# A change to a kernel

A Trainium2 kernel in raw Bass. Each change is traced through the code before it is run; then its result is given, and at the end why.

## The inputs

From the reference program:

~~~python
D_MODEL = 1024
BATCH = 1
SEQ = 256
DEPTH = 1
N_BRANCH = 4
BRANCH_WIDTH = 512
RWKV_HEADS = 8
RWKV_HEAD_DIM = BRANCH_WIDTH // RWKV_HEADS
RWKV_DECAY_RANK = 64
RWKV_ICL_RANK = 64
RWKV_VALUE_RANK = 32
RWKV_GATE_RANK = 128
RWKV_LNX_EPS = 64e-5
HGRN_HEADS = 4
HGRN_HEAD_DIM = BRANCH_WIDTH // HGRN_HEADS
MLSTM_HEADS = 4
MLSTM_HEAD_DIM = BRANCH_WIDTH // MLSTM_HEADS
CHUNK = 64
LRU_BLOCKS = 8
LRU_BLOCK_DIM = BRANCH_WIDTH // LRU_BLOCKS
LRU_C = 8.0
CONV_WIDTH = 4
N_EXPERTS = 32
TOP_K = 4
D_EXPERT = 1024
SWIGLU_LIMIT = 7.0
SWIGLU_ALPHA = 1.702
EXPERT_BLOCK = 128
D_PLE = 256
LN_EPS = 1e-5
NORM_EPS = 1e-6
DEEPNORM_ALPHA = (2 * DEPTH) ** 0.25
DEEPNORM_BETA = (8 * DEPTH) ** -0.25
RWKV_SPLITS = (BRANCH_WIDTH, BRANCH_WIDTH, BRANCH_WIDTH, RWKV_DECAY_RANK, RWKV_ICL_RANK, RWKV_GATE_RANK)
RWKV_COLS = 3 * BRANCH_WIDTH + RWKV_DECAY_RANK + RWKV_ICL_RANK + RWKV_GATE_RANK
HGRN_COLS = 4 * BRANCH_WIDTH
MLSTM_COLS = 4 * BRANCH_WIDTH + 2 * MLSTM_HEADS
def setup_inputs(seed=0):
    out = dict(first_inputs(seed))
    for name, value in second_inputs(seed + 1).items():
        if name != "x":
            out[name + "_2"] = value
    return out
def setup_inputs(seed=0):
    import zlib
    import numpy as np
    out = dict(_drawn_inputs(seed))
    spreads = {}
    factors = {'rwkv_w2': 2.7,
     'rwkv_lnx_b': 3.67,
     'mlstm_conv_b': 3.399,
     'mlstm_i_bias': 200.0,
     'lru_bx': 7.214,
     'lru_ba': 8.0,
     'expert_b_gu': 4.614,
     'expert_b_down': 3.439,
     'ev_a_q_norm_2': 8.0,
     'ev_a_k_norm_2': 8.0,
     'od_c_q_norm_2': 8.0,
     'od_c_k_norm_2': 8.0,
     'od_c_sinks_2': 8.0,
     'od_d_scale_2': 3.005}
    for name, (base, spread) in spreads.items():
        noise = np.random.default_rng([zlib.crc32(name.encode()), seed]).standard_normal(out[name].shape)
        drawn = base * np.exp(spread * noise) if base else spread * noise
        out[name] = jnp.asarray(drawn.astype(out[name].dtype))
    for name, factor in factors.items():
        out[name] = (out[name] * factor).astype(out[name].dtype)
    return out
~~~

## The kernel

This version passes the check below. Parts that the changes do not touch are left out, as marked.

~~~python
from contextlib import ExitStack
import numpy as np
import concourse.bass as bass
from concourse import mybir
F32 = mybir.dt.float32
ALU = mybir.AluOpType
ACT = mybir.ActivationFunctionType
AX = mybir.AxisListType
P = 128
T1 = 256
META = 16
T2 = T1 + META
# ... lines 13 to 22 left out
RC = 16
# ... lines 24 to 94 left out
def constants():
    i = np.arange(P)
    c = {}
    c["eye"] = np.eye(P)
# ... lines 99 to 113 left out
    t = np.arange(T1)
    every = np.ones((P, 1))
    c["restart_rwkv"] = every * (t % RC != 0)
    c["restart_row"] = every * (t != 0)
    pair, tm, col_pair, col_tm = i // RC % 4, i % RC, i[:64] // RC, i[:64] % RC
# ... lines 119 to 124 left out
    levels = [np.eye(P)]
# ... lines 126 to 147 left out
    return {k: np.ascontiguousarray(v, dtype=np.float32) for k, v in c.items()}
CONST_SETS = {"all": ["eye", "ones", "ones_pair"],
# ... lines 150 to 154 left out
              "ret": ["rot", "cos", "sin", "ret_q", "ret_k"], "ret_heads": ["ret_mask", "head_gather", "head_spread"],
              "odd": ["swa_mask", "pool_inv", "pair_gather", "pair_spread"]}
class Signal:
    def __init__(self, sem, count=0):
        self.sem, self.posts, self.takes, self.turn, self.turn_post = sem, count, count, None, None
# ... lines 160 to 162 left out
    def post(self):
        self.posts += 1
        return self.sem, 1
    def take(self, n=1):
        self.takes += n
        return self.sem, self._value(self.takes, self.turn)
    def posted(self):
        return self.sem, self._value(self.posts, self.turn_post)
# ... lines 171 to 173 left out
    def begin(self, i, per, posts=False):
        if posts:
            self.turn_post, self._p0 = (i, per), self.posts
        else:
            self.turn, self._t0 = (i, per), self.takes
    def end(self, times, posts=False):
        if posts:
            per, self.turn_post = self.turn_post[1], None
            assert self.posts - self._p0 == per, (self.sem, "posts", self.posts - self._p0, per)
            self.posts = self._p0 + per * times
# ... lines 184 to 187 left out
def counters(signals):
    return [(q.posts, q.takes) for q in signals]
def set_counters(signals, saved):
    for q, (posts, takes) in zip(signals, saved):
        q.posts, q.takes = posts, takes
class Weights:
    def __init__(self, ring, loaded, used):
        self.ring, self.loaded, self.used, self.at, self.pending, self.turn = ring, loaded, used, 0, None, None
    def take(self, pe, n=1):
        chunk, place = divmod(self.at, CHUNK_TILES)
        slot = chunk % SLOTS
        assert place + n <= CHUNK_TILES
        if place == 0:
            uses = chunk // SLOTS + 1
            if self.turn is not None:
                uses = self.turn[0] * self.turn[1] + uses
            pe.wait_ge(self.loaded[slot], uses * 16)
            assert self.pending is None
            if chunk:
                self.pending = (chunk - 1) % SLOTS
        self.at += n
        return self.ring[:, slot, place * P:(place + n) * P]
# ... lines 210 to 215 left out
def recycle(K):
    K.spare += [(s.sem, s.posts) for s in K.counts if s.takes in (s.start, s.posts)]
    K.counts = []
def matmul(K, out, lhsT, rhs, start, stop, signal=None):
    ins = K.nc.tensor.matmul(out, lhsT, rhs, start=start, stop=stop)
    if signal is not None:
        ins.then_inc(*signal.post())
    elif K.weights.pending is not None:
        ins.then_inc(K.weights.used[K.weights.pending], 1)
        K.weights.pending = None
    return ins
def stream_linear(K, pe, n_out, x, k_tiles, tokens, ready, free, banks=(0, 1, 2, 3), side=None, x_ready=None):
# ... lines 228 to 247 left out
def linker(eng, chain):
    def then(ins):
        ins.then_inc(*chain.post())
        eng.wait_ge(*chain.posted())
    return then
class Norm:
    def __init__(self, K, st, name, x, out, lhsT, count, eps, mean=True, whole=False, banks=(4, 5)):
        self.K, self.x, self.out, self.lhsT, self.count, self.eps, self.mean, self.whole = \
# ... lines 256 to 290 left out
    def dve(self, dve, chain, last):
        K, c = self.K, 1.0 / self.count
        if self.mean:
            dve.drain().then_inc(*self.given.post())
            if self.whole:
                dve.wait_ge(*self.summed.take())
                dve.tensor_scalar(self.rstd[:, :], K.bank[self.banks[0]][:, 0:self.t], c, None, ALU.mult).then_inc(*chain.post())
                dve.wait_ge(*chain.posted())
                mean = self.rstd[:, :].rearrange("p (a t) -> p a t", a=1).to_broadcast([P, self.n, self.t])
                dve.tensor_tensor(out=self.out, in0=self.x, in1=mean, op=ALU.subtract).then_inc(*chain.post())
            else:
                parts = self._parts()
                dve.wait_ge(*self.summed.take(len(parts)))
                for b, i, m in parts:
                    dve.scalar_tensor_tensor(out=flat(self.out[:, i:i + m, :]), in0=K.bank[b][:, 0:m * self.t], scalar=-c,
                                             in1=flat(self.x[:, i:i + m, :]), op0=ALU.mult, op1=ALU.add).then_inc(*chain.post())
            dve.wait_ge(*chain.posted())
# ... lines 308 to 313 left out
        for b, i, m in parts:
# ... lines 315 to 317 left out
            ins.then_inc(*(self.var if (b, i, m) == parts[-1] else chain).post())
        dve.wait_ge(*self.root.take())
        dve.reciprocal(self.rstd[:, :], self.rstd[:, :]).then_inc(*chain.post())
        dve.wait_ge(*chain.posted())
# ... lines 322 to 325 left out
class HeadNorm:
    def __init__(self, K, st, name, n, squares, gather, spread, count, sum_bank, banks):
        self.K, self.n, self.squares, self.gather_by, self.spread_by, self.count, self.sum_bank, self.banks = \
            K, n, squares, gather, spread, count, sum_bank, banks
        self.rows = st.enter_context(K.nc.sbuf_tensor(name + "_head_rms", [HEAD_ROWS, T2], F32))
        self.squared, self.gathered, self.var, self.root, self.inverse, self.ready, self.free, self.chain = \
# ... lines 332 to 359 left out
def end_stage(K):
# ... lines 361 to 369 left out
        act.drain().then_inc(K.stage_done, 1)
        act.wait_ge(K.stage_done, 3 * n)
    @K.block.vector
    def _(dve):
        dve.drain().then_inc(K.stage_done, 1)
        dve.wait_ge(K.stage_done, 3 * n)
    @K.block.gpsimd
    def _(pool):
        pool.wait_ge(K.stage_done, 3 * n)
def load_constants(K, st, name):
    out = {}
    for c in CONST_SETS[name]:
        out[c] = st.enter_context(K.nc.sbuf_tensor(f"c_{name}_{c}", [P, K.const_dram[c].shape[1]], F32))
    load(K, [(out[c][:, :], K.const_dram[c]) for c in CONST_SETS[name]])
    return out
def load(K, pairs):
    @K.block.gpsimd
    def _(pool):
        for dst, src in pairs:
            pool.dma_start(dst, src).then_inc(K.small_loaded, 16)
    K.small_loads += len(pairs)
def log_sigmoid(K, st, name, x, out):
    a = st.enter_context(K.nc.sbuf_tensor(name + "_abs", list(x.shape), F32))
# ... lines 393 to 396 left out
    def act_log(act, chain):
        act.wait_ge(*abs_ready.take())
        act.activation(a[:, :], a[:, :], ACT.Exp, scale=-1.0).then_inc(*chain.post())
        act.wait_ge(*chain.posted())
# ... lines 401 to 406 left out
def rwkv_branch(K):
    nc, block, bank, col = K.nc, K.block, K.bank, K.col
    T = T1
    y = K.y_branch[:, 0]
    with ExitStack() as st:
        def sb(name, shape):
            return st.enter_context(nc.sbuf_tensor("rwkv_" + name, shape, F32))
        con = load_constants(K, st, "rwkv")
        w2a2, g2 = sb("w2a2", [P, W]), sb("g2", [P, W])
        load(K, [(w2a2[:, :], K.dram["rwkv_w2a2"]), (g2[:, :], K.dram["rwkv_g2"])])
        loads = 16 * K.small_loads
# ... lines 418 to 425 stand in the diff
        with ExitStack() as middle:
            tw, sg, av, lw, kk, nrm, en = (middle.enter_context(nc.sbuf_tensor("rwkv_" + n, shape, F32)) for n, shape in (
                ("tanh_w", [64, T]), ("sig_g", [P, T]), ("a", [P, 4, T]), ("log_w", [P, 4, T]), ("kk", [P, 4, T]),
                ("kk_norm", [P, 4, T]), ("exp_neg", [P, 4, T])))
        bonus = sq
# ... lines 431 to 487 left out
        def _(dve):
# ... lines 489 to 507 left out
                ins = dve.tensor_tensor_scan(out=lsum[:, q, :], data0=con["restart_rwkv"][:, :], data1=lw[:, q, :],
                                             initial=0.0, op0=ALU.mult, op1=ALU.add)
                then(ins)
            dve.tensor_tensor(out=lprev[:, :, :], in0=lsum[:, :, :], in1=lw[:, :, :], op=ALU.subtract).then_inc(*sums_ready.post())
            for q in range(4):
                then(dve.tensor_scalar(kk[:, q, :], k[:, q, :], col("rwkv_k_k", q), None, ALU.mult))
# ... lines 514 to 520 stand in the diff
            then(dve.reciprocal(nrm[:, :, :], nrm[:, :, :]))
            then(dve.tensor_tensor(out=nrm[:, :, :], in0=kk[:, :, :], in1=nrm[:, :, :], op=ALU.mult))
            dve.wait_ge(*exps_ready.take())
            then(dve.scalar_tensor_tensor(out=at[:, :, :], in0=nrm[:, :, :], scalar=-1.0, in1=lprev[:, :, :], op0=ALU.mult, op1=ALU.mult))
            then(dve.tensor_tensor(out=bt[:, :, :], in0=nrm[:, :, :], in1=av[:, :, :], op=ALU.mult))
            then(dve.tensor_tensor(out=bt[:, :, :], in0=bt[:, :, :], in1=en[:, :, :], op=ALU.mult))
            then(dve.tensor_tensor(out=rt[:, :, :], in0=r, in1=ew[:, :, :], op=ALU.mult))
            then(dve.tensor_tensor(out=kk[:, :, :], in0=r, in1=kt[:, :, :], op=ALU.mult))
# ... lines 529 to 534 left out
            then(dve.tensor_tensor(out=kt[:, :, :], in0=kt[:, :, :], in1=en[:, :, :], op=ALU.mult))
# ... lines 536 to 538 left out
        rwkv_chunks(K, st, con, ops, ew, y)
# ... lines 540 to 557 left out
def rwkv_chunks(K, st, con, ops, ew, y):
    nc, block, bank = K.nc, K.block, K.bank
    NCH, R = T1 // RC, 64
    def sb(name, shape):
        return st.enter_context(nc.sbuf_tensor("rwkv_" + name, shape, F32))
    cur = sb("chunk", [P, 5, R])
    xar = sb("ar_by_pair", [P, 2, 4 * (R + RC)])
    state = sb("state", [P, 4, 64])
    mt_b, mt_k, m_b = sb("mt_b", [P, 2, R]), sb("mt_k", [P, 2, R]), sb("m_b", [P, R])
# ... lines 567 to 569 left out
    x1, x2, x4, x8 = (sb(n, [P, R]) for n in ("x1", "x2", "x4", "x8"))
    rhs, u, y_rows = sb("rhs", [P, 64]), sb("u", [P, 64]), sb("y_rows", [P, 64])
    to_pe, to_dve, rows_ready, rows_sb, y_sb, y_turned, y_done, chain = (
        new_signal(K, "rwc_" + n) for n in ("for_tensor", "for_vector", "rows_ready", "rows_sb", "y_rows", "y_turned", "y_done", "chain"))
    rows_too = rows_sb.reader()
    halves = (slice(0, 64), slice(64, P))
    eye = K.con["eye"]
    def product(out, lhsT, rhs, start=True, stop=True):
        for h in halves:
            ins = nc.tensor.matmul(out(h), lhsT(h), rhs(h), start=start, stop=stop)
        return ins
    def gate():
# ... lines 582 to 610 stand in the diff
            product(lambda h: bank[1][h, 0:R], lambda h: m2[h, :], lambda h: x1[h, :])
            product(lambda h: bank[2][h, 0:R], lambda h: m2t[h, :], lambda h: m2[h, :])
            product(lambda h: bank[3][h, 0:R], lambda h: m2[h, :], lambda h: m2t[h, :]).then_inc(*to_dve.post())
            v = lambda h: rows_vbk[h, 0, :]
            product(lambda h: bank[6][h, 0:64], lambda h: mt_k[h, 0, :], v, False, True).then_inc(*to_dve.post())
            product(lambda h: bank[7][h, 0:64], lambda h: mt_k[h, 1, :], v, False, False)
            growth = lambda h: bank[5][h, 0:256]
            by = lambda x: lambda h: x[h, :, :].rearrange("p a v -> p (a v)")
            pe.wait_ge(*to_pe.take())
            gate()
            product(lambda h: bank[0][h, 0:R], lambda h: m4t[h, :], lambda h: m4[h, :])
            product(lambda h: bank[1][h, 0:R], lambda h: m4[h, :], lambda h: x2[h, :]).then_inc(*to_dve.post())
            product(growth, lambda h: rows_vbk[h, 2, :], by(v_by), True, False)
# ... lines 624 to 636 stand in the diff
            for q in (to_pe, rows_sb, y_sb):
                q.end(NCH)
    @block.scalar
    def _(act):
        with act.Fori(0, NCH) as i:
            rows_ready.begin(i, 1)
            y_turned.begin(i, 2)
            y_done.begin(i, 1, posts=True)
            act.wait_ge(*rows_ready.take())
            act.activation(rows_vbk[:, :, :].rearrange("p a v -> p (a v)"), bank[3][:, 0:192], ACT.Copy).then_inc(*rows_sb.post())
            act.wait_ge(*y_turned.take())
            act.activation(y_rows[:, :], bank[7][:, 0:64], ACT.Copy).then_inc(*y_sb.post())
            act.wait_ge(*y_turned.take())
            act.activation(y[:, :, bass.ds(i * RC, RC)], bank[4][:, 0:64].rearrange("p (a t) -> p a t", a=4), ACT.Copy)\
               .then_inc(*y_done.post())
            rows_ready.end(NCH)
            y_turned.end(NCH)
            y_done.end(NCH, posts=True)
    @block.vector
    def _(dve):
        then = linker(dve, chain)
        then(dve.memset(xar[:, :, :], 0.0))
        then(dve.memset(state[:, :, :], 0.0))
# ... lines 660 to 676 stand in the diff
            dve.wait_ge(*rows_too.take())
            dve.tensor_tensor(out=v_by[:, :, :], in0=by_pair(rows_vbk[:, 0, :]), in1=pair, op=ALU.mult)
            dve.tensor_tensor(out=x1[:, :], in0=mt_b[:, 0, :], in1=con["rwkv_one"][:, :], op=ALU.add)
            dve.wait_ge(*to_dve.take())
            dve.tensor_copy(m2[:, :], bank[0][:, 0:R])
            dve.tensor_copy(m2t[:, :], bank[1][:, 0:R]).then_inc(*to_pe.post())
            dve.wait_ge(*to_dve.take())
            dve.tensor_tensor(out=x2[:, :], in0=x1[:, :], in1=bank[1][:, 0:R], op=ALU.add)
            dve.tensor_copy(m4[:, :], bank[2][:, 0:R])
            dve.tensor_copy(m4t[:, :], bank[3][:, 0:R]).then_inc(*to_pe.post())
            dve.wait_ge(*to_dve.take())
            dve.tensor_copy(rhs[:, :], bank[6][:, 0:64])
# ... lines 689 to 703 stand in the diff
        dve.wait_ge(*y_done.posted())
def hgrn_branch(K):
    nc, block, bank, col = K.nc, K.block, K.bank, K.col
    T = T1
    y = K.y_branch[:, 1]
    with ExitStack() as st:
        def sb(name, shape):
            return st.enter_context(nc.sbuf_tensor("hgrn_" + name, shape, F32))
        con = load_constants(K, st, "hgrn")
# ... lines 713 to 721 left out
        v_ready, v_free, inputs = new_signal(K, "hg_v_ready"), new_signal(K, "hg_v_free"), new_signal(K, "hg_inputs")
# ... lines 723 to 729 left out
        def _(pe):
            stream_linear(K, pe, 12, lambda kt: K.x[:, kt, 0:T], DT, T, z_ready, z_free)
            stream_tokens(K, pe, lambda kt: K.x[:, kt, :], [(0, P), (P, P)], 4, v_ready, v_free, (4, 5))
            for level in range(9):
                pe.wait_ge(*level_ready.take())
                if level < 8:
                    for h in range(4):
                        for b in range(2):
                            at = h * T + b * P
                            ins = nc.tensor.matmul(bank[(2 * h + b) // 4 + 2 * (level % 2)][:, (2 * h + b) % 4 * P:(2 * h + b) % 4 * P + P],
                                                   kl[:, at:at + P], ql[:, at:at + P], start=True, stop=True)
# ... lines 741 to 746 left out
            for h in range(4):
                o = bank[4 + h // 2][:, h % 2 * T:(h % 2 + 1) * T]
                cols = slice(h * P, (h + 1) * P)
# ... lines 750 to 755 left out
        def _(act):
# ... lines 757 to 764 left out
            act.activation(flat(k[:, :, :]), flat(f[:, :, :]), ACT.Sigmoid, scale=-1.0).then_inc(*inputs.post())
# ... lines 766 to 787 left out
        def _(dve):
# ... lines 789 to 792 left out
            dve.wait_ge(*inputs.take())
# ... lines 794 to 835 left out
def mlstm_branch(K):
    nc, block, bank, col = K.nc, K.block, K.bank, K.col
    T = T1
    y = K.y_branch[:, 2]
    with ExitStack() as st:
        def sb(name, shape):
            return st.enter_context(nc.sbuf_tensor("mlstm_" + name, shape, F32))
        con = load_constants(K, st, "mlstm")
        wg, gb = sb("w_gates", [P, DT, 8]), sb("gate_bias", [4, 2])
        load(K, [(wg[:, :, :], K.dram["mlstm_w_gates"]), (gb[:, :], K.dram["mlstm_gate_bias"])])
# ... lines 846 to 867 left out
        def _(pe):
            def side(n):
                if n == 3:
                    pe.wait_ge(K.small_loaded, loads)
                    for f in range(2):
                        for kt in range(DT):
                            ins = nc.tensor.matmul(bank[6 + f][0:4, 0:T], wg[:, kt, 4 * f:4 * f + 4], K.x[:, kt, 0:T],
                                                   start=kt == 0, stop=kt == DT - 1)
                        ins.then_inc(*gate_ready.post())
            stream_linear(K, pe, 12, lambda kt: K.x[:, kt, 0:T], DT, T, z_ready, z_free, side=side)
            pe.wait_ge(*rows_ready.take())
            for b in range(2):
                nc.tensor.transpose(bank[2][:, 4 * b:4 * b + 4], gs[:, b * P:(b + 1) * P], K.con["eye"][0:4, 0:4])
# ... lines 881 to 884 left out
            stream_tokens(K, pe, lambda kt: K.x[:, kt, :], [(0, P), (P, P)], 4, v_ready, v_free, (0, 1))
# ... lines 886 to 978 left out
def lru_branch(K):
    nc, block, bank, col = K.nc, K.block, K.bank, K.col
    T = T1
    y = K.y_branch[:, 3]
    with ExitStack() as st:
        def sb(name, shape):
            return st.enter_context(nc.sbuf_tensor("lru_" + name, shape, F32))
        wx = sb("wx_wa", [P, 8, P])
        load(K, [(wx[:, :, :], K.dram["lru_w"])])
# ... lines 988 to 1000 left out
        def _(pe):
            def gate(j):
                if j >= 4:
                    pe.wait_ge(*g_free.take())
                nc.tensor.matmul(bank[4 + j % 4][:, 0:T], wx[:, j, :], xc[:, j % 4, :], start=True, stop=True).then_inc(*g_ready.post())
            def side(n):
# ... lines 1007 to 1009 left out
                if n >= 12:
                    gate(n - 12)
            stream_linear(K, pe, 8, lambda kt: K.x[:, kt, 0:T], DT, T, z_ready, z_free, side=side)
            for j in range(4, 8):
                gate(j)
# ... lines 1015 to 1060 left out
def merge(K):
    nc, block, bank, col = K.nc, K.block, K.bank, K.col
    T = T1
    with ExitStack() as st:
        def sb(name, shape):
            return st.enter_context(nc.sbuf_tensor("merge_" + name, shape, F32))
        gate, prod = sb("gate", [P, 2, T]), sb("product", [P, 2, T])
# ... lines 1068 to 1092 left out
        def _(act):
            for i in range(4 * DT):
# ... lines 1095 to 1097 left out
                act.activation(gate[:, i % 2, :], bank[i % 2][:, 0:T], ACT.Sigmoid).then_inc(*g_sb.post())
# ... lines 1099 to 1101 left out
        def _(dve):
            then = linker(dve, link)
            for i in range(4 * DT):
# ... lines 1105 to 1108 left out
                dve.tensor_tensor(out=dst, in0=bank[2 + i % 2][:, 0:T], in1=gate[:, i % 2, :], op=ALU.mult).then_inc(*b_free.post())
# ... lines 1110 to 1127 left out
def router_and_ple(K):
    nc, block, bank = K.nc, K.block, K.bank
    T = T1
    with ExitStack() as st:
        def sb(name, shape):
            return st.enter_context(nc.sbuf_tensor("router_" + name, shape, F32))
        rw, rb = sb("w", [P, DT, NE]), sb("bias", [P, NE])
        p_in, bd = sb("p", [P, 2, T]), sb("b_down", [NE, D])
        load(K, [(rw[:, :, :], K.dram["router_w"]), (rb[:, :], K.dram["router_b"]), (p_in[:, :, :], K.dram["p"]),
# ... lines 1137 to 1143 left out
        con = load_constants(K, st, "router")
# ... lines 1145 to 1161 left out
                        ins = nc.tensor.transpose(bank[4 + half][:, k * P:(k + 1) * P], K.x[:, 4 * half + k, b * P:(b + 1) * P], K.con["eye"][:, :])
# ... lines 1163 to 1165 left out
            nc.tensor.matmul(bank[6][:, 0:NE], con["before"][:, :], K.chosen[:, 0, 0:NE], start=True, stop=True)
            nc.tensor.matmul(bank[6][:, NE:2 * NE], K.con["ones"][:, :], K.chosen[:, 0, 0:NE], start=True, stop=False)
            nc.tensor.matmul(bank[6][:, NE:2 * NE], con["before"][:, :], K.chosen[:, 1, 0:NE], start=False, stop=True)
# ... lines 1169 to 1173 left out
                ins = nc.tensor.transpose(bank[4][0:NE, b * P:(b + 1) * P], K.gates_rows[:, b, 0:NE], K.con["eye"][:, :])
# ... lines 1175 to 1232 left out
def experts(K):
    nc, block, bank = K.nc, K.block, K.bank
    T, S, HW = T1, SLOTS_SMALL, D // 2
    with ExitStack() as st:
        def sb(name, shape):
            return st.enter_context(nc.sbuf_tensor("expert_" + name, shape, F32))
        con = load_constants(K, st, "experts")
        bgu = sb("b_gu", [NE, 2 * D])
        load(K, [(bgu[:, :], K.dram["expert_b_gu"])])
# ... lines 1242 to 1246 left out
        gate, sg, h = sb("gate_part", [P, 4, HW]), sb("sigmoid", [P, 4, HW]), sb("hidden", [P, 4, HW])
# ... lines 1248 to 1252 left out
        assert K.weights.at % (CHUNK_TILES * SLOTS) == 0
        LINKS = 6
        rows = (slice(0, S), slice(S, 2 * S))
        def both(eng, i, signals, body):
            tokens = eng.value_load(K.load_of[0:1, bass.ds(i, 1)], min_val=0, max_val=T)
            saved, at, pending = counters(signals), K.weights.at, K.weights.pending
# ... lines 1259 to 1262 left out
            if eng is nc.tensor:
                K.weights.at, K.weights.pending = at, pending
# ... lines 1265 to 1288 left out
        def _(pe):
            eye = K.con["eye"][:, :]
# ... lines 1291 to 1296 left out
            def turn_next(pe):
                pe.wait_ge(*xs_sb.take())
                for j in range(4):
                    ins = nc.tensor.transpose(bank[4][:, j * P:(j + 1) * P], xs[:, j * P:(j + 1) * P], eye)
                ins.then_inc(*xt_ready.post())
            def few(pe):
# ... lines 1303 to 1307 left out
                for b in range(2):
                    nc.tensor.transpose(bank[2][:, b * P:(b + 1) * P], spread[:, b, :, :].rearrange("p a s -> p (a s)"), eye)
                gather_next(pe)
                pe.wait_ge(*h_ready.take())
                for j in range(4):
                    ins = nc.tensor.transpose(bank[5][:, j * P:(j + 1) * P], h[:, 0, j * P:(j + 1) * P], eye)
# ... lines 1314 to 1322 left out
            def many(pe):
# ... lines 1324 to 1331 left out
                for b in range(2):
                    for k in range(DT):
                        ins = nc.tensor.transpose(bank[2 * b + k // 4][:, k % 4 * P:(k % 4 + 1) * P], h[:, 2 * b + k // 4, k % 4 * P:(k % 4 + 1) * P], eye)
# ... lines 1335 to 1344 left out
            with pe.Fori(0, NE) as i:
                for q, n in taken:
                    q.begin(i, n)
# ... lines 1348 to 1352 left out
            K.weights.at += EXPERT_TILES * (NE - 1)
        @block.scalar
        def _(act):
# ... lines 1356 to 1358 left out
            def few(act):
                act.wait_ge(*gate_sb.take())
                act.activation(sg[:, 0, :], gate[:, 0, :], ACT.Sigmoid, scale=1.702).then_inc(*sig_ready.post())
# ... lines 1362 to 1366 left out
            def many(act):
                act.wait_ge(*gate_sb.take())
                act.activation(flat(sg[:, :, :]), flat(gate[:, :, :]), ACT.Sigmoid, scale=1.702).then_inc(*sig_ready.post())
# ... lines 1370 to 1380 left out
            with act.Fori(0, NE) as i:
                for q, n in taken:
                    q.begin(i, n)
# ... lines 1384 to 1387 left out
        def _(dve):
# ... lines 1389 to 1391 left out
            def even_out(dve, before):
                while link.posts < before + LINKS:
                    dve.memset(pad[:, link.posts - before:link.posts - before + 1], 0.0).then_inc(*link.post())
# ... lines 1395 to 1398 left out
            def select_next(dve, e):
                dve.tensor_copy(sel[:, :], K.con["eye"][0:NE, e].to_broadcast([NE, P])).then_inc(*sel_ready.post())
            def few(dve, e, after):
                before = link.posts
# ... lines 1403 to 1408 left out
                dve.tensor_scalar(gate[:, 0, :], bank[0][:, :], 7.0, None, ALU.min).then_inc(*gate_sb.post())
                dve.wait_ge(*sig_ready.take())
                then(dve.tensor_tensor(out=gate[:, 0, :], in0=gate[:, 0, :], in1=sg[:, 0, :], op=ALU.mult))
                dve.wait_ge(*up_ready.take())
                then(dve.tensor_scalar(h[:, 0, :], bank[1][:, :], 7.0, -7.0, ALU.min, ALU.max))
                dve.scalar_tensor_tensor(out=h[:, 0, :], in0=h[:, 0, :], scalar=1.0, in1=gate[:, 0, :], op0=ALU.add, op1=ALU.mult)\
# ... lines 1415 to 1425 left out
            def many(dve, e, after):
                before = link.posts
# ... lines 1428 to 1430 left out
                for n in range(4):
                    ins = dve.tensor_scalar(gate[:, n, :], bank[n][:, :], 7.0, None, ALU.min)
                ins.then_inc(*gate_sb.post())
                dve.wait_ge(*sig_ready.take())
                then(dve.tensor_tensor(out=flat(gate[:, :, :]), in0=flat(gate[:, :, :]), in1=flat(sg[:, :, :]), op=ALU.mult))
# ... lines 1436 to 1439 left out
                dve.scalar_tensor_tensor(out=flat(h[:, :, :]), in0=flat(h[:, :, :]), scalar=1.0, in1=flat(gate[:, :, :]), op0=ALU.add, op1=ALU.mult)\
# ... lines 1441 to 1452 left out
            pick_next(dve, slice(0, 1))
            select_next(dve, slice(0, 1))
            dve.wait_ge(*gathered.take())
            dve.tensor_copy(xs[:, :], bank[3][:, :]).then_inc(*xs_sb.post())
            with dve.Fori(0, NE) as i:
                e, after = bass.ds(i, 1), bass.ds(i + 1, 1)
                for q, n in taken:
                    q.begin(i, n)
                link.begin(i, LINKS, posts=True)
# ... lines 1462 to 1465 left out
                link.end(NE, posts=True)
    end_stage(K)
def second_norm(K):
    nc, block, bank, col = K.nc, K.block, K.bank, K.col
    with ExitStack() as st:
        ln = Norm(K, st, "l2", K.acc[:, :, :], K.acc[:, :, :], K.con["ones"][:, :], D, 1e-5, whole=True)
        link, normed = new_signal(K, "l2_dve_chain"), new_signal(K, "l2_normed")
        load(K, [(K.x[:, :, 0:META], K.dram["meta"])])
# ... lines 1474 to 1476 left out
        def _(pe):
            for j in range(DT):
                for b in range(2):
                    ins = nc.tensor.transpose(bank[j // 2][:, j % 2 * T1 + b * P:j % 2 * T1 + (b + 1) * P], K.moe[:, b, j * P:(j + 1) * P],
                                              K.con["eye"][:, :])
# ... lines 1482 to 1509 left out
        self.K = K
# ... lines 1511 to 1540 left out
def swiglu(K, gain, layer, last=False):
    nc, block, bank = K.nc, K.block, K.bank
    T = T2
    name = f"{gain[:4]}_{layer}"
    with ExitStack() as st:
        def sb(n, shape):
            return st.enter_context(nc.sbuf_tensor(name + n, shape, F32))
# ... lines 1548 to 1591 left out
class Attention:
    def __init__(self, K, st, name, q, k, v, mask, out, sink=None):
        self.K, self.q, self.k, self.v, self.mask, self.out, self.sink = K, q, k, v, mask, out, sink
        sb = lambda n, s: st.enter_context(K.nc.sbuf_tensor(name + n, s, F32))
# ... lines 1596 to 1598 left out
        self.s_ready, self.max_ready, self.e_ready, self.p_ready, self.t_ready, self.pt_ready, self.o_ready, self.o_free, self.chain, self.ac = \
# ... lines 1600 to 1603 left out
    def tensor(self, pe):
        K, nc, bank = self.K, self.K.nc, self.K.bank
# ... lines 1606 to 1609 left out
        def values(n):
# ... lines 1611 to 1615 left out
            for kt, (k0, kn) in enumerate(Q3):
                ins = nc.tensor.matmul(bank[4 + n % 2][r:r + 64, 0:qn], self.v(h, kt)[0:kn, :], self.pt[0:kn, n % 2, kt, 0:qn],
                                       start=kt == 0, stop=kt == 2)
# ... lines 1619 to 1621 left out
        for n, (h, qt, q0, qn) in enumerate(all_turns):
            pe.wait_ge(*self.p_ready.take())
            for kt, (k0, kn) in enumerate(Q3):
                ins = nc.tensor.transpose(bank[2 + n % 2][0:kn, kt * P:kt * P + qn], self.p[0:qn, n % 2, k0:k0 + kn], K.con["eye"][0:qn, 0:qn])
# ... lines 1626 to 1632 left out
    def scalar(self, act):
        K, bank = self.K, self.K.bank
        all_turns = self.turns()
        def turned(n):
# ... lines 1637 to 1641 left out
            else:
                for kt in range(2):
                    act.activation(self.pt[:, b, kt, 0:qn], bank[2 + b][:, kt * P:kt * P + qn], ACT.Copy)
# ... lines 1645 to 1655 left out
    def vector(self, dve):
        K, bank = self.K, self.K.bank
        then = linker(dve, self.chain)
# ... lines 1659 to 1690 left out
def even_mixer(K):
    nc, block, bank, col = K.nc, K.block, K.bank, K.col
    T = T2
    with ExitStack() as outer:
        def sb(st, name, shape):
            return st.enter_context(nc.sbuf_tensor("even_" + name, shape, F32))
        y = sb(outer, "y", [P, 12, T])
        bq = sb(outer, "bq_bk", [P, 8, T])
        bg = sb(outer, "bg", [P, 8, T])
        bv = sb(outer, "bv", [P, 3, D])
        ret_con = load_constants(K, outer, "ret")
        with ExitStack() as st:
            con = load_constants(K, st, "even")
            early = ExitStack()
            score, gains = sb(st, "score", [P, 3, T]), sb(st, "gains", [P, 2])
            aqk, av = sb(st, "aq_ak", [P, 8, T]), sb(st, "av", [P, 3, W])
            heads = HeadNorm(K, st, "ev", 8, y[:, 4:12], con["pair_gather"], con["pair_spread"], 64, 6, (4, 5))
            wiw = sb(early, "w_iw", [P, DT, 8])
            load(K, [(wiw[:, :, :], K.dram["ev_w_iw"]), (gains[:, :], K.dram["ev_gains"])])
            loads = 16 * K.small_loads
            hn, iq = sb(early, "hn", [P, DT, T]), sb(early, "iq_ik", [P, 5, T])
# ... lines 1712 to 1717 left out
            attn = Attention(K, st, "dsa", lambda h: aqk[64 * (h % 2):64 * (h % 2) + 64, h // 2, :],
                             lambda h: aqk[64 * (h % 2):64 * (h % 2) + 64, 4 + h // 2, :],
                             lambda h, kt: av[:, kt, 64 * h:64 * h + 64], lambda qt: score[:, qt, :], y)
            @block.tensor
            def _(pe):
                def index_scores(n):
# ... lines 1724 to 1726 left out
                    rr = slice(64 * (h % 2), 64 * (h % 2) + 64)
# ... lines 1728 to 1806 left out
        retention(K, ret_con, bq, bg, bv, y)
        out_projection(K, "ev", y, 12)
def retention(K, con, bqk, bg, bv, y):
    nc, block, bank = K.nc, K.block, K.bank
    T = T2
    with ExitStack() as st:
        def sb(name, shape):
            return st.enter_context(nc.sbuf_tensor("ret_" + name, shape, F32))
        rotation_loads = 16 * K.small_loads
        con = dict(con, **load_constants(K, st, "ret_heads"))
# ... lines 1817 to 1819 left out
        r_ready, r_free, rotated, s_ready, s_sb, o_ready, o_free, link, normed = \
            (new_signal(K, "re_" + n) for n in ("turned", "turned_read", "rotated", "scores_ready", "scores_sb", "out_ready", "out_free", "chain", "normed"))
# ... lines 1822 to 1825 left out
        def _(pe):
# ... lines 1827 to 1834 left out
            def scores(h):
                rr = slice(64 * (h % 2), 64 * (h % 2) + 64)
# ... lines 1837 to 1892 left out
    block, bank = K.block, K.bank
# ... lines 1894 to 1910 left out
def odd_mixer(K):
    nc, block, bank, col = K.nc, K.block, K.bank, K.col
    T = T2
    with ExitStack() as st:
        def sb(name, shape):
            return st.enter_context(nc.sbuf_tensor("odd_" + name, shape, F32))
        con = load_constants(K, st, "odd")
        gains, sinks, dmix = sb("gains", [P, 2]), sb("sinks", [P, 8]), sb("d_mix", [P, 4, P])
        load(K, [(gains[:, :], K.dram["od_gains"]), (sinks[:, :], K.dram["od_sinks"]), (dmix[:, :, :], K.dram["od_mix"])])
# ... lines 1920 to 1927 left out
        z_ready, z_free, v_ready, v_free, link = (new_signal(K, "od_" + n) for n in ("z_ready", "z_free", "v_ready", "v_free", "chain"))
# ... lines 1929 to 1931 left out
        attn = Attention(K, st, "swa", lambda h: cqk[64 * (h % 2):64 * (h % 2) + 64, h // 2, :],
                         lambda h: cqk[64 * (h % 2):64 * (h % 2) + 64, 4 + h // 4, :],
                         lambda h, kt: cv[:, kt, 64 * (h // 4):64 * (h // 4) + 64],
# ... lines 1935 to 2000 left out
SMALL = {"rwkv_w2a2": (P, W), "rwkv_g2": (P, W), "mlstm_w_gates": (P, DT, 8), "mlstm_gate_bias": (4, 2), "lru_w": (P, 8, P),
         "router_w": (P, DT, NE), "router_b": (P, NE), "p": (P, 2, T1), "expert_b_down": (NE, D), "expert_b_gu": (NE, 2 * D), "meta": (P, DT, META),
         "ev_w_iw": (P, DT, 8), "ev_gains": (P, 2), "od_gains": (P, 2), "od_sinks": (P, 8), "od_mix": (P, 4, P)}
def build(nc, upto=len(STAGES)):
    K = Kernel()
    K.nc = nc
# ... lines 2007 to 2009 left out
    x_in = dram("x_t", (P, DT, T1))
    cols_in = dram("columns", (P, N_COLS))
    K.dram = {n: dram("in_" + n, s) for n, s in SMALL.items()}
    K.const_dram = {n: dram("const_" + n, v.shape) for n, v in constants().items()}
    out = dram("out_t", (P, DT, T1), "ExternalOutput")
    with ExitStack() as ctx:
        def sb(name, shape):
            return ctx.enter_context(nc.sbuf_tensor(name, shape, F32))
        sem = lambda name: ctx.enter_context(nc.semaphore(name))
        K.new_semaphore, K.spare, K.counts = sem, [], []
        K.bank = [ctx.enter_context(nc.psum_tensor(f"bank{i}", [P, 512], F32)) for i in range(8)]
        ring = sb("weight_ring", [P, SLOTS, CHUNK_TILES * P])
        K.x = sb("x", [P, DT, T2])
        K.cols = sb("columns_sb", [P, N_COLS])
        K.col = lambda name, j: K.cols[:, COL_AT[name] + j:COL_AT[name] + j + 1]
        loaded = [sem(f"weights_loaded{i}") for i in range(SLOTS)]
        used = [sem(f"weights_used{i}") for i in range(SLOTS)]
        K.weights = Weights(ring, loaded, used)
        K.small_loaded, K.small_loads = sem("small_loaded"), 0
        K.x_loaded, K.cols_loaded, K.stage_done, stored = sem("x_loaded"), sem("cols_loaded"), sem("stage_done"), sem("stored")
        K.stages = 0
        K.rms = RmsOfX(K, ctx)
        K.block = ctx.enter_context(nc.Block())
        @K.block.sync
        def _(sp):
            sp.dma_start(K.x[:, :, 0:T1], x_in).then_inc(K.x_loaded, 16)
# ... lines 2036 to 2038 left out
            with sp.Fori(1, K_ROUNDS[0]) as i:
                for slot in range(SLOTS):
                    sp.wait_ge(used[slot], i)
                    sp.dma_start(ring[:, slot, :], stream[bass.ds(i * SLOTS + slot, 1), :, :].rearrange("a p n -> (a p) n"))\
                        .then_inc(loaded[slot], 16)
        K.con = {c: sb("c_" + c, [P, K.const_dram[c].shape[1]]) for c in CONST_SETS["all"]}
        load(K, [(K.con[c][:, :], K.const_dram[c]) for c in CONST_SETS["all"]])
        with ExitStack() as first:
            K.y_branch = first.enter_context(nc.sbuf_tensor("y_branches", [P, 4, WT, T1], F32))
            for s in STAGES[:min(upto, 5)]:
                s(K)
        with ExitStack() as moe:
            K.gates = moe.enter_context(nc.sbuf_tensor("gates", [NE, T1], F32))
# ... lines 2052 to 2055 left out
            K.acc = moe.enter_context(nc.sbuf_tensor("moe_sum", [P, DT, T1], F32))
# ... lines 2057 to 2067 left out
def layout(inputs):
    a = {k: np.asarray(v) for k, v in inputs.items()}
    kt = lambda w: w.reshape(-1, P, w.shape[-1]).transpose(1, 0, 2)
# ... lines 2071 to 2075 left out
    at = 0
    for name, idx, ks, cols, order in tile_groups():
        w = src[name] if name in src else a[name] if idx is None else a[name][idx]
        for c0 in range(0, 1):
# ... lines 2080 to 2084 left out
            for q, (k, c) in enumerate(seq):
                t = at + q
                stream[t // CHUNK_TILES, :, t % CHUNK_TILES, :] = w[k * P:(k + 1) * P, c:c + P]
            at += n
    arrays = {"weight_stream": stream.reshape(N_CHUNKS, P, CHUNK_TILES * P)}
    arrays["x_t"] = a["x"][0].T.reshape(DT, P, T1).transpose(1, 0, 2)
    arrays["columns"] = np.concatenate([a[n].reshape(-1, P).T for n, _ in COLUMNS], 1)
    small = {
        "rwkv_w2a2": np.concatenate([a["rwkv_w2"][0], a["rwkv_a2"][0]], 0), "rwkv_g2": a["rwkv_g2"][0],
        "mlstm_w_gates": kt(a["w_in_first"][:, 1792 + 2048 + 2048:1792 + 2048 + 2056]),
        "mlstm_gate_bias": np.stack([a["mlstm_i_bias"][0], a["mlstm_f_bias"][0]], 1),
        "router_w": kt(a["router_w"][0]), "router_b": np.broadcast_to(a["router_b"][0], (P, NE)),
        "p": a["p"][0, 0].T.reshape(2, P, T1).transpose(1, 0, 2), "expert_b_down": a["expert_b_down"][0],
        "expert_b_gu": a["expert_b_gu"][0],
        "meta": a["meta_tokens_2"].T.reshape(DT, P, META).transpose(1, 0, 2),
        "ev_w_iw": kt(ev[:, 2112:2120]),
# ... lines 2101 to 2110 left out
    arrays.update({"in_" + n: v for n, v in small.items()})
    arrays.update({"const_" + n: v for n, v in constants().items()})
    return {k: np.ascontiguousarray(v) for k, v in arrays.items()}
def kernel(**inputs):
# ... lines 2115 to 2117 left out
    arrays = layout(inputs)
# ... lines 2119 to 2121 left out
    return np.ascontiguousarray(y.transpose(1, 0, 2).reshape(D, T1).T.reshape(1, T1, D))
~~~

## The check

Each version is built for the chip and then run in the instruction-level simulator with its race detector on. The run must end, and the outputs must be finite and agree with the reference within bounds. A version can fail by a data race, a semaphore race, a deadlock, NaN or inf, wrong values, a read of memory that it has not written, or a refusal by the build. The simulator fills memory that was never written with NaN and refuses most reads of bytes that still belong to an earlier tile. The race detector takes semaphore waits and drains, with what follows from them, as order. Queue order serves between TensorE's matmuls and transposes, except in the row-tile case below; on another engine it does not order a compute instruction's write after an earlier compute instruction's read, whatever the distance. It also counts as data races, when nothing orders them, two engines on one PSUM bank and 32-partition quadrant, reads included; two matmuls from different row tiles of one tiling mode into one bank and quadrant; and two Pool instructions in which different Q7 cores both read or both write the same 16 partitions, the cores being counted from each operand's start partition. A wait on an engine's compute instruction covers its earlier compute instructions. Most reads of SBUF or PSUM bytes last written under another tensor's name are refused, padding included.

## Change 1, to the kernel above

~~~diff
--- before.py
+++ after.py
@@ -418,8 +418,8 @@
         zs = sb("shifted", [P, 14, T])
         g, lsum, lprev, sq = (sb(n, [P, 4, T]) for n in ("g", "log_sum", "log_prev", "kk_sq"))
         ew = lsum
-        ops = sb("chunk_inputs", [P, 5, 4, T])
-        at, rt, bt, kt = (ops[:, n] for n in range(4))
+        ops = sb("chunk_inputs", [P, 5, 4, T + RC])
+        at, rt, bt, kt = (ops[:, n, :, 0:T] for n in range(4))
         with ExitStack() as early:
             z = early.enter_context(nc.sbuf_tensor("rwkv_z", [P, 14, T + 1], F32))
             diff = early.enter_context(nc.sbuf_tensor("rwkv_diff", [P, T], F32))
@@ -514,7 +514,7 @@
             dve.tensor_tensor(out=sq[:, :, :], in0=kk[:, :, :], in1=kk[:, :, :], op=ALU.mult).then_inc(*sq_ready.post())
             for q in range(4):
                 then(dve.tensor_scalar(kt[:, q, :], av[:, q, :], -1.0, col("rwkv_k_a", q), ALU.add, ALU.mult))
-            then(dve.tensor_copy(ops[:, 4], v))
+            then(dve.tensor_copy(ops[:, 4, :, 0:T], v))
             then(dve.scalar_tensor_tensor(out=kt[:, :, :], in0=kt[:, :, :], scalar=1.0, in1=k, op0=ALU.add, op1=ALU.mult))
             dve.wait_ge(*nrm_ready.take())
             then(dve.tensor_scalar(nrm[:, :, :], nrm[:, :, :], 1e-12, None, ALU.max))
@@ -582,29 +582,33 @@
         nc.tensor.matmul(bank[0][0:32, 511:512], eye[:, 0:32], eye[:, 0:1], start=True, stop=True)
     @block.tensor
     def _(pe):
-        with pe.Fori(0, NCH) as i:
-            to_pe.begin(i, 7)
-            rows_sb.begin(i, 1)
-            y_sb.begin(i, 1)
-            pe.wait_ge(*to_pe.take())
+        def products_of_inputs():
             gate()
             ar = lambda h: cur[h, 0:2, :].rearrange("p a n -> p (a n)")
             product(lambda h: bank[0][h, 0:2 * R], lambda h: cur[h, 2, :], ar)
             product(lambda h: bank[1][h, 0:2 * R], lambda h: cur[h, 3, :], ar)
             product(lambda h: bank[2][h, 0:R], lambda h: cur[h, 0, :], lambda h: cur[h, 2, :]).then_inc(*to_dve.post())
+        def rows_by_step():
             for n, x in enumerate((4, 2, 3)):
                 ins = product(lambda h: bank[3][h, n * 64:(n + 1) * 64], lambda h: cur[h, x, :], lambda h: eye[h, h])
             ins.then_inc(*rows_ready.post())
+        pe.wait_ge(*to_pe.take())
+        products_of_inputs()
+        rows_by_step()
+        with pe.Fori(0, NCH) as i:
+            to_pe.begin(i, 7)
+            rows_sb.begin(i, 1)
+            y_sb.begin(i, 1)
             of_state = lambda a, p, first: product(lambda h: bank[6 + a][h, 0:64], lambda h: xar[h, a, p * R:(p + 1) * R],
                                                    lambda h: state[h, p, :], first, False)
-            for p in range(4):
-                of_state(1, p, p == 0)
             pe.wait_ge(*to_pe.take())
             gate()
             product(lambda h: bank[0][h, 0:R], lambda h: mt_b[h, 0, :], lambda h: m_b[h, :])
             product(lambda h: bank[1][h, 0:R], lambda h: m_b[h, :], lambda h: mt_b[h, 0, :]).then_inc(*to_dve.post())
             for p in range(4):
                 of_state(0, p, p == 0)
+            for p in range(4):
+                of_state(1, p, p == 0)
             pe.wait_ge(*to_pe.take())
             pe.wait_ge(*rows_sb.take())
             gate()
@@ -624,13 +628,15 @@
             pe.wait_ge(*to_pe.take())
             gate()
             product(lambda h: bank[1][h, 0:R], lambda h: m8[h, :], lambda h: x4[h, :]).then_inc(*to_dve.post())
+            pe.wait_ge(*to_pe.take(2))
+            gate()
+            product(lambda h: bank[6][h, 0:64], lambda h: x8[h, :], lambda h: rhs[h, :]).then_inc(*to_dve.post())
+            products_of_inputs()
             pe.wait_ge(*to_pe.take())
             gate()
-            product(lambda h: bank[6][h, 0:64], lambda h: x8[h, :], lambda h: rhs[h, :]).then_inc(*to_dve.post())
-            pe.wait_ge(*to_pe.take())
-            gate()
+            product(lambda h: bank[7][h, 0:64], lambda h: mt_b[h, 1, :], lambda h: u[h, :], False, True).then_inc(*y_turned.post())
             product(growth, lambda h: rows_vbk[h, 1, :], by(u_by), False, True).then_inc(*to_dve.post())
-            product(lambda h: bank[7][h, 0:64], lambda h: mt_b[h, 1, :], lambda h: u[h, :], False, True).then_inc(*y_turned.post())
+            rows_by_step()
             pe.wait_ge(*y_sb.take())
             gate()
             product(lambda h: bank[4][h, 0:64], lambda h: y_rows[h, :], lambda h: eye[h, h]).then_inc(*y_turned.post())
@@ -660,17 +666,19 @@
         pair = con["rwkv_pair"][:, :].rearrange("p (a v) -> p a v", a=4)
         def by_pair(x):
             return x.rearrange("p (a v) -> p a v", a=1).to_broadcast([P, 4, 64])
-        with dve.Fori(0, NCH) as i:
-            to_dve.begin(i, 8)
-            rows_too.begin(i, 1)
-            chain.begin(i, 2, posts=True)
-            now = bass.ds(i * RC, RC)
+        then(dve.memset(ops[:, :, :, T1:T1 + RC], 0.0))
+        def inputs(now):
             for a in range(2):
                 own = xar[:, a, :].rearrange("p (a n) -> p a n", a=4)[:, :, 0:RC]
                 dve.tensor_copy(own, ops[:, a, :, now])
             dve.tensor_copy(cur[:, :, :].rearrange("p n (q t) -> p (n q) t", t=RC),
                             ops[:, :, :, now].rearrange("p n q t -> p (n q) t")).then_inc(*to_pe.post())
-            dve.wait_ge(*to_dve.take())
+        inputs(slice(0, RC))
+        dve.wait_ge(*to_dve.take())
+        with dve.Fori(0, NCH) as i:
+            to_dve.begin(i, 8)
+            rows_too.begin(i, 1)
+            chain.begin(i, 3, posts=True)
             then(dve.tensor_tensor(out=flat(mt_b[:, :, :]), in0=bank[0][:, 0:2 * R], in1=con["rwkv_before"][:, :], op=ALU.mult))
             dve.tensor_tensor(out=flat(mt_k[:, :, :]), in0=bank[1][:, 0:2 * R], in1=con["rwkv_before"][:, :], op=ALU.mult)
             dve.tensor_tensor(out=m_b[:, :], in0=bank[2][:, 0:R], in1=con["rwkv_after"][:, :], op=ALU.mult).then_inc(*to_pe.post())
@@ -689,15 +697,16 @@
             dve.wait_ge(*to_dve.take())
             dve.tensor_tensor(out=x4[:, :], in0=x2[:, :], in1=bank[1][:, 0:R], op=ALU.add)
             dve.tensor_copy(m8[:, :], bank[0][:, 0:R]).then_inc(*to_pe.post())
+            inputs(bass.ds(i * RC + RC, RC))
             dve.wait_ge(*to_dve.take())
             dve.tensor_tensor(out=x8[:, :], in0=x4[:, :], in1=bank[1][:, 0:R], op=ALU.add).then_inc(*to_pe.post())
             dve.wait_ge(*to_dve.take())
             dve.tensor_copy(u[:, :], bank[6][:, 0:64])
             dve.tensor_tensor(out=u_by[:, :, :], in0=by_pair(bank[6][:, 0:64]), in1=pair, op=ALU.mult).then_inc(*to_pe.post())
-            dve.wait_ge(*to_dve.take())
+            dve.wait_ge(*to_dve.take(2))
             then(dve.tensor_tensor(out=flat(state[:, :, :]), in0=flat(state[:, :, :]), in1=bank[5][:, 0:256], op=ALU.add))
             decay = ew[:, :, bass.ds(i * RC + RC - 1, 1)].to_broadcast([P, 4, 64])
-            dve.tensor_tensor(out=state[:, :, :], in0=state[:, :, :], in1=decay, op=ALU.mult)
+            then(dve.tensor_tensor(out=state[:, :, :], in0=state[:, :, :], in1=decay, op=ALU.mult))
             to_dve.end(NCH)
             rows_too.end(NCH)
             chain.end(NCH, posts=True)
~~~

### Trace

1. The hunks, in order.
- `ops` grows to `[P, 5, 4, T + RC]` (272 columns); `at, rt, bt, kt` and the `v` copy use columns 0:256.
- TensorE: `products_of_inputs` (banks 0, 1, 2, one `to_dve` post) and `rows_by_step` (bank 3, one `rows_ready` post) run once before the loop, after one `to_pe` take; `of_state(1, …)` (bank 7) moves behind `of_state(0, …)`.
- TensorE tail: `to_pe.take(2)`, the bank 6 product, `products_of_inputs()`, then bank 7 (`y_turned`), growth (bank 5), `rows_by_step()`.
- VectorE: memset of `ops[..., 256:272]`, `inputs` once before the loop plus one `to_dve` take; `chain` 3 posts per trip.
- VectorE tail: `inputs(next chunk)` after `m8`; `to_dve.take(2)`; the decay multiply gets `then`.

2. Counts. VectorE posts `to_pe` once before, then per trip: `m_b`, `m2t`, `m4t`, `m8`, `inputs`, `x8`, `u_by` = 7. TensorE takes 1+1+1+1+2+1 = 7. In trip 0 the posts are 2 to 8 and the waits 2, 3, 4, 5, 7, 8; trip 15 ends at 113 on both sides. TensorE posts `to_dve` once before, then m2/m2t, x2/m4/m4t, bank 6 rhs, m8/x4, x8, u, inputs, growth = 8. VectorE waits 2 to 7, then 9. `chain`: `mt_b`, add, decay = 3, matching `begin(i, 3)`. Each semaphore has one posting engine. The counts agree.

3. New bytes. The last trip reads `ds(15*16+16, 16)` = 256:272, inside 272 columns, written by the memset under the name of `ops` and followed by `then`. The shape change adds 5·4·16·4 = 1280 bytes per partition; the total cannot be formed from the printed lines. The merge `(n q)` keeps a uniform stride of 272, so the rearrange holds.

4. Is `cur` or `xar` overwritten too early? `inputs(next)` follows VectorE's wait for `to_dve` 5 (m8/x4 product). That product is issued after both `of_state` groups and after the previous `rows_by_step`, and a wait on an engine's compute instruction covers its earlier compute instructions. TensorE reads the new `cur` after `take(2)` = 7, which includes the `inputs` post 6. Both directions are closed.

5. `state`. The decay write is followed by `then`, so VectorE waits for it before posting `m_b` of the next trip. TensorE's `of_state` calls follow the wait on that post. The `state` add follows the wait for 9, which covers the earlier `of_state` reads.

6. Banks 0, 1, 2 at the tail. `products_of_inputs` writes them after `to_pe` 7, the `x8` post, which covers VectorE's last reads of banks 0, 1 (`x4`, `m8`, `x8`) and 2 (`m4`). While they are written VectorE reads bank 6 only. It reads banks 0 to 2 next trip after waiting for 9. The `gate()` write to `bank[0][0:32, 511:512]` after `y_sb` is a separate case, taken in step 8. Bank 6: written after post 7, which covers the `rhs` copy; next trip's `of_state(0)` follows the `u_by` post.

7. Banks 3, 7, 4, 5 and `rows_vbk`.
- Bank 3: the tail `rows_by_step` follows `to_pe` 8, which covers the `m4t` read. ScalarE's copy of trip i+1 is waited for by `rows_sb.take()` before `m4t` is written there again.
- `rows_vbk`: ScalarE overwrites it after `rows_ready`, posted after growth and the bank 7 `v` product. VectorE's `v_by` read precedes `to_pe` 8, which precedes that post.
- Bank 7: next trip's `of_state(1, 0)` follows `y_sb.take()`, so ScalarE's read is done.
- Bank 5: VectorE's add precedes, through `then`, the `m_b` post.
- Bank 4: TensorE's write of trip i+1 follows `y_sb` i+1, posted by a later ScalarE instruction than the trip i read.
- `rows_ready` ends with 17 posts against 16 takes. `recycle` keeps only signals with `s.takes in (s.start, s.posts)`, so this one is simply not reused. The extra bank 3 write precedes the bank 4 product, which VectorE's final `y_done` wait covers.

8. The last `gate()`. The tail reads `pe.wait_ge(*y_sb.take())`, `gate()`, bank 4 product. `gate` is `matmul(bank[0][0:32, 511:512], …)`, a TensorE write to bank 0, quadrant 0. In trip 0 it runs after ScalarE copied bank 7, which needs only `y_turned` 1. Meanwhile VectorE passes `to_dve` 9 (growth, issued right after the bank 7 product), runs add and decay, and starts trip 1 with `then(dve.tensor_tensor(out=flat(mt_b…), in0=bank[0][:, 0:2 * R], …))`, a read of bank 0 over all 128 partitions.

9. Does anything order the gate against that read? Gate before read: VectorE's last wait is on the growth product, issued before this gate, so it does not cover the gate; no other wait stands between. Read before gate: the gate waits on `y_sb`, a ScalarE post that follows `y_turned` from TensorE; the latest VectorE event behind it is `u_by`, post 8 of trip 0. TensorE's next `to_pe` wait, 9, comes after the gate. Neither direction is ordered.

10. In the old code the same read followed `dve.wait_ge(*to_dve.take())` on the top-of-trip products, issued after that gate, so it was covered. That wait left the loop head with the change. The columns differ (511 against 0:128), but the Trainium skill's page "PSUM — Partial Sum Buffer" states that two engines on one bank and quadrant collide even at disjoint columns, and the check counts this as a data race. The gate's `start=True` clears only bank 0's written bits, not data, so values of `mt_b` are not altered by it otherwise.

11. Remaining places. Bank 7's group still opens with `of_state(1, 0)` with `first` true and closes with the `u` product; bank 6's reopens with `start=True` for `u`. The new neighbours of `products_of_inputs` and `rows_by_step` go to different banks for each half's partitions, and `eye[h, h]` and `cur[h]` share row halves as before. The waits form no cycle: ScalarE's `rows_ready` i+1 is posted before TensorE waits on `y_sb` i, and ScalarE needs it only after `y_done` i.

12. Weighing. Counts, bounds and data flow close. One pair stays open on every trip boundary from 0 to 1 onward: TensorE's `gate()` write to bank 0, partitions 0:32, after `y_sb`, against VectorE's read of `bank[0][:, 0:128]` for `mt_b`. The missing order is structural, not dependent on schedule. The expected first failure is a PSUM bank conflict reported as a data race at the end of trip 0.

Verdict before the run: it fails with a data race (chance of passing: 10 in 100).

### Result

The version failed with a data race.

~~~text
PsumBankConflict: PSUM bank conflict (core 0): DVE READ(bank0) and the earlier PE WRITE(bank0) both use PSUM bank 0, partitions 0-31, and nothing orders them: the earlier instruction is PE instruction #205 and engine DVE is only synchronized with PE instructions through #198.
Prior Instruction I-606 :  PE Matmult wait:S[rwc_y_rows]>=R[PE_tmp_548] out=[dt.float32@bank0_set+511:[[512, 32], [1, 1]]] in=[dt.float32@c_eye_set:[[128, 128], [1, 1]], dt.float32@c_eye_set:[[128, 128], [1, 32]]] start_tensor_calc=True stop_tensor_calc=True tile_size=(128, 32) tile_position=(0, 0) 
Current Instruction I-657 : DVE TensorTensor out=[dt.float32@rwkv_mt_b_set:[[128, 128], [1, 128]]] in=[dt.float32@bank0_set:[[512, 128], [1, 128]], dt.float32@c_rwkv_rwkv_before_set:[[128, 128], [1, 128]]] op=AluOpType.mult  update:S[rwc_chain]++1
~~~

## Trying a fix

Steps 8 and 9 found it: PE #205, I-606, is the `gate()` behind `rwc_y_rows`, writing bank 0 column 511; I-657 is the `mt_b` multiply, DVE being synchronized only through PE #198. The repair takes that gate off bank 0; bank 4 is already ordered by `y_sb`.

~~~diff
--- before.py
+++ after.py
@@ -579,6 +579,6 @@
             ins = nc.tensor.matmul(out(h), lhsT(h), rhs(h), start=start, stop=stop)
         return ins
-    def gate():
-        nc.tensor.matmul(bank[0][0:32, 511:512], eye[:, 0:32], eye[:, 0:1], start=True, stop=True)
+    def gate(b=0):
+        nc.tensor.matmul(bank[b][0:32, 511:512], eye[:, 0:32], eye[:, 0:1], start=True, stop=True)
     @block.tensor
     def _(pe):
@@ -639,5 +639,5 @@
             rows_by_step()
             pe.wait_ge(*y_sb.take())
-            gate()
+            gate(4)
             product(lambda h: bank[4][h, 0:64], lambda h: y_rows[h, :], lambda h: eye[h, h]).then_inc(*y_turned.post())
             for q in (to_pe, rows_sb, y_sb):
~~~

The gate then writes the bank that the next product writes, under the same wait; ScalarE's earlier read of bank 4 precedes its `y_sb` post. The product restarts its own columns, so the cleared bits cost nothing. The other gates follow `to_pe` waits that cover VectorE's reads of bank 0, or precede growth. No count or space changes. The remaining risk is a later fault hidden by this stop, perhaps in left-out lines; the recount shows none. Chance of passing: 88 in 100.

The patched version passed the check.

The run confirms that no check fires once the gate behind `y_sb` writes bank 4, though not on a chip. The patch cures the fault: that write leaves bank 0, which VectorE reads for `mt_b`, and no wait is added. The early products and the later bank 7 group stay, so nothing of the change is given up. The gates behind `to_pe` waits stay on bank 0, and the printed loop shows no other place to mend.

## Why change 1 failed

The check and the Trainium skill's page "PSUM — Partial Sum Buffer" agree: two engines on one bank and 32-partition quadrant collide even at disjoint columns. Before the change, VectorE's `to_dve` wait at the loop head, on products issued after that gate, kept the two apart. On a chip an overlap in time raises `PSUM_COLLISION` and can give the reader wrong data (not run).

The trace in hindsight. The forecast was right. Steps 8 to 10 decided it, and they hold. Step 3 holds too: the memset goes through `then`, and `n` steps 1088, four times the 272 of `q`, so the merged `(n q)` has the uniform stride of 272. The words "no other wait stands between" in step 9 pass over VectorE's two `chain` waits, after the add and the decay, which order VectorE only with itself. Steps 2, 6 and 7 rely for some waits and posts on loop lines between the hunks, which are printed in the kernel above. The words in step 11 that the new neighbours "go to different banks for each half's partitions" do not fit the code: each `product` writes both halves of one bank, and `rows_by_step` writes bank 3 in all six of its matmuls. They do not clash, because each half keeps to its own row tile and its own quadrants. The patched version changes only the bank of that gate, and its pass settles for the simulator the unformed space total and the 17 posts against 16 takes of `rows_ready`.

To carry over. When work is rotated across a loop boundary and a wait leaves the loop head, find for each engine the last instruction of the other engine that its remaining waits cover. List what the other engine issues after that instruction, one-column dummy matmuls included. Where such an instruction shares a PSUM bank and quadrant with an access that the first engine makes before its next wait, something must order the two, in one direction or the other.
